# A change to a kernel

A Trainium2 kernel in raw Bass. Each change is traced through the code before it is run; then its result is given, and at the end why.

## The inputs

From the reference program:

~~~python
D_MODEL = 1024
BATCH = 1
SEQ = 1024
DEPTH = 1
GRID_W = 64
CTX_LEN = 256
A_HEADS = 4
A_DQK = 128
A_DV = 256
A_QK_WIDTH = A_HEADS * A_DQK
A_WIDTH = A_HEADS * A_DV
MLSTM_CHUNK = 128
SHORT_CONV_W = 5
B_GROUPS = 4
B_WIDTH = 1024
B_CHUNK = 128
ROWS_PER_CHUNK = B_CHUNK // GRID_W
D_FF = -(-(8 * D_MODEL) // (3 * 256)) * 256
N_MOD = 6
EPS = 1e-6
IN_SIZES = (A_QK_WIDTH, A_QK_WIDTH, A_WIDTH, A_WIDTH, 4 * A_HEADS, B_WIDTH, B_WIDTH, D_MODEL, D_MODEL)
IN_WIDTH = sum(IN_SIZES)
IN_SPLITS = tuple(int(s) for s in np.cumsum(IN_SIZES)[:-1])
kernel_name = 'hybrid_mlstm_gmlp_diffusion_block'
_drawn_inputs = setup_inputs
def setup_inputs(seed: int = 0) -> dict:
    key = jax.random.key(seed)
    ks = jax.random.split(key, 24)
    L, D = DEPTH, D_MODEL
    def nrm(k, shape, scale):
        return jax.random.normal(k, shape, jnp.float32) * scale
    gate_i = nrm(ks[11], (L, 2, A_HEADS), 0.1)
    gate_f = jnp.linspace(3.0, 6.0, A_HEADS, dtype=jnp.float32) + nrm(ks[12], (L, 2, A_HEADS), 0.1)
    gate_b = jnp.stack([gate_i, gate_f], axis=2).reshape(L, 4 * A_HEADS)
    return {
        'x': nrm(ks[0], (BATCH, SEQ, D), 1.0),
        'c': nrm(ks[1], (BATCH, D), 1.0),
        'ctx': nrm(ks[2], (BATCH, CTX_LEN, D), 1.0),
        'c_ctx': nrm(ks[3], (D,), 1.0),
        'w_ada': nrm(ks[4], (L, D, N_MOD * D), 0.5 * D ** -0.5),
        'b_ada': nrm(ks[5], (L, N_MOD * D), 0.02),
        'norm1_g': 1.0 + nrm(ks[6], (L, D), 0.1),
        'norm2_g': 1.0 + nrm(ks[7], (L, D), 0.1),
        'w_in': nrm(ks[8], (L, D, IN_WIDTH), D ** -0.5),
        'conv_w': nrm(ks[9], (L, SHORT_CONV_W, 2 * A_QK_WIDTH), SHORT_CONV_W ** -0.5),
        'conv_b': nrm(ks[10], (L, 2 * A_QK_WIDTH), 0.02),
        'gate_b': gate_b,
        'head_g': 1.0 + nrm(ks[13], (L, A_HEADS, A_DV), 0.1),
        'vnorm_g': 1.0 + nrm(ks[14], (L, B_WIDTH), 0.1),
        'w_spatial': nrm(ks[15], (L, B_GROUPS, B_CHUNK, B_CHUNK), 0.5 * B_CHUNK ** -0.5),
        'b_spatial': 1.0 + nrm(ks[16], (L, B_GROUPS, B_CHUNK), 0.1),
        'w_pa': nrm(ks[17], (L, A_WIDTH, D), A_WIDTH ** -0.5),
        'w_pb': nrm(ks[18], (L, B_WIDTH, D), B_WIDTH ** -0.5),
        'w_out': nrm(ks[19], (L, D, D), D ** -0.5),
        'w_ff1': nrm(ks[20], (L, D, D_FF), D ** -0.5),
        'w_ff3': nrm(ks[21], (L, D, D_FF), D ** -0.5),
        'w_ff2': nrm(ks[22], (L, D_FF, D), D_FF ** -0.5),
        'final_g': 1.0 + nrm(ks[23], (D,), 0.1),
    }
def setup_inputs(seed=0):
    import zlib
    import numpy as np
    out = dict(_drawn_inputs(seed))
    spreads = {}
    factors = {'ctx': 6.6,
     'c_ctx': 3.809,
     'b_ada': 2.676,
     'norm1_g': 3.007,
     'conv_b': 64.0,
     'head_g': 5.695,
     'vnorm_g': 8.0,
     'b_spatial': 4.552,
     'norm2_g': 4.788}
    for name, (base, spread) in spreads.items():
        noise = np.random.default_rng([zlib.crc32(name.encode()), seed]).standard_normal(out[name].shape)
        drawn = base * np.exp(spread * noise) if base else spread * noise
        out[name] = __import__('jax').numpy.asarray(drawn.astype(out[name].dtype))
    for name, factor in factors.items():
        out[name] = (out[name] * factor).astype(out[name].dtype)
    return out
~~~

## The kernel

This version passes the check below. Parts that the changes do not touch are left out, as marked.

~~~python
from contextlib import ExitStack
import concourse.bass as bass
from concourse import mybir
F32 = mybir.dt.float32
F32R = mybir.dt.float32r
I32 = mybir.dt.int32
ALU = mybir.AluOpType
ACT = mybir.ActivationFunctionType
AX = mybir.AxisListType.X
ds = bass.ds
P = 128
D = 1024
KT = D // P
NLAT, NCTX = 1024, 256
LT, CT = NLAT // P, NCTX // P
TT = LT + CT
HALF = 512
HEADS, DQK, DV = 4, 128, 256
L = 128
DFF = 2816
CW = 256
NFB = DFF // CW
EPS = 1e-6
TAPS = 5
GM = 40
PAD = TAPS // 2
CQ, CK, CV, CO, CG, CU, CVB, CGA, CGB = 0, 512, 1024, 2048, 3072, 3088, 4112, 5136, 6160
NEG = -1.0e30
DVA = DV + 2
QSCALE = 0.25 * DQK ** -0.5
N_H, N_V, N_U, N_PB, N_PA, N_O, N_F = 0, 12, 16, 20, 28, 36, 40
T_H, T_V, T_U, T_PB, T_PA, T_O, T_X, T_F = 0, 40, 56, 64, 80, 88, 104, 112
HT = 10
FT = 12
A, B, C = 0, 1, 2
LINKS_H, LINKS_U = 76, 4
MAGIC = float(0x5F3759DF)
def tile_of(direction, j):
    if direction == 0:
        return j
    return CT - 1 - j if j < CT else TT + CT - 1 - j
class Chain:
    def __init__(self, eng, semaphore):
        self.eng, self.sem, self.base, self.i, self.per, self.n = eng, semaphore, 0, 0, 0, 0
    def link(self, instruction):
        self.n += 1
        instruction.then_inc(self.sem, 1)
        self.eng.wait_ge(self.sem, self.i * self.per + (self.base + self.n))
    def enter(self, i, per):
        self.base, self.n, self.i, self.per = self.base + self.n, 0, i, per
    def leave(self, passes):
        assert self.n == self.per, (self.n, self.per)
        self.base, self.n, self.i, self.per = self.base + passes * self.per, 0, 0, 0
def build(nc, x, c, ctx, c_ctx, w_ada, b_ada, norm1_g, norm2_g, w_in, conv_w, conv_b, gate_b, head_g,
          vnorm_g, w_spatial, b_spatial, w_pa, w_pb, w_out, w_ff1, w_ff3, w_ff2, final_g, out):
    def rows_first(w):
        return w.rearrange("o (k p) n -> (o p) k n", p=P)
# ... lines 58 to 61 left out
    ya_dram = nc.dram_tensor("ya_dram", [P, KT, NLAT], F32, kind="Internal").ap()
    es = ExitStack()
    with es:
        def sb(name, shape, dt=F32, stack=es):
            return stack.enter_context(nc.sbuf_tensor(name, shape, dt))
        def sem(name):
            return es.enter_context(nc.semaphore(name))
        ident = sb("ident", [P, P])
        one1 = sb("one1", [P, 1])
        gb8 = sb("gb8", [8, 2])
        cols = sb("cols", [P, P])
        cols2 = sb("cols2", [P, 16])
        csil = sb("csil", [P, 2, KT])
        mod = sb("mod", [P, 6, KT])
        b1 = sb("b1", [P, 2, 2 * KT])
        a1 = sb("a1", [P, 2, KT])
        a2 = sb("a2", [P, KT])
        note = sb("note", [P, 17])
        rs = sb("rs", [P, 4, 16])
        R_hi = sb("R_hi", [P, KT, NLAT], F32R)
        with ExitStack() as tmp:
            rows1 = sb("rows1", [P, P], stack=tmp)
            rows2 = sb("rows2", [16, P], stack=tmp)
# ... lines 85 to 92 left out
        with ExitStack() as sH:
# ... lines 94 to 101 left out
            with ExitStack() as s1:
                mask = sb("mask", [P, 2, L], stack=s1)
                G5 = sb("G5", [P, 5, 8, TT], stack=s1)
# ... lines 105 to 114 left out
                kT = sb("kT", [P, TT * P], stack=s1)
                WB = sb("WB", [P, 2, NLAT], stack=s1)
# ... lines 117 to 120 left out
                with ExitStack() as s2:
                    frow = sb("frow", [8, TT * P], stack=s2)
                    lrow = sb("lrow", [8, TT * P], stack=s2)
                    urow = sb("urow", [8, TT * P], stack=s2)
                    brow = sb("brow", [8, TT * P], stack=s2)
                    mrow = sb("mrow", [8, TT * P], stack=s2)
                    mpv = sb("mpv", [8, TT + 1], stack=s2)
                    dg8 = sb("dg8", [8, 2, 8, TT], stack=s2)
                    zer = sb("zer", [8, L], stack=s2)
                    ones8 = sb("ones8", [8, P], stack=s2)
                    revr = kT
                kw = sb("kw", [P, 2, TT, DQK], stack=s1)
                Hh = sb("Hh", [P, LT, DV], stack=s1)
                sgo = sb("sgo", [P, 2, NLAT], stack=s1)
        with ExitStack() as sU:
            with ExitStack() as s3:
                V = sb("V", [P, LT, D], stack=s3)
# ... lines 138 to 140 left out
                xs = sb("xs", [P, LT, D], stack=s4)
# ... lines 142 to 159 left out
            fg = sb("fg", [P, D], stack=sF)
            with ExitStack() as s7:
                xn = sb("xn", [P, LT, D], stack=s7)
# ... lines 163 to 170 left out
        PD = [es.enter_context(nc.psum_tensor(f"PD{s}", [P, 2 * HALF], F32)) for s in range(2)]
        PM = es.enter_context(nc.psum_tensor("PM", [P, 4 * HALF], F32))
        consts = sem("consts")
        vec_in = sem("vec_in")
# ... lines 175 to 180 left out
        tile_done = sem("tile_done")
        slot_free = [sem(f"slot_free{s}") for s in range(2)]
# ... lines 183 to 185 left out
        vecT = sem("vecT")
# ... lines 187 to 204 left out
        gates_mm = sem("gates_mm")
        sig_arg = sem("sig_arg")
        sig_ln = sem("sig_ln")
        row_ready = sem("row_ready")
        gcol_done = sem("gcol_done")
        exp_arg = sem("exp_arg")
        g5_ready = sem("g5_ready")
# ... lines 212 to 257 left out
        x2_in = sem("x2_in")
        gB_mm = sem("gB_mm")
        xn2_ready = sem("xn2_ready")
        h2_hi = sem("h2_hi")
        h2_lo = sem("h2_lo")
        sa_ready = sem("sa_ready")
        f_hi_d = sem("f_hi_d")
        f_lo_d = sem("f_lo_d")
        fg_in = sem("fg_in")
        g2_ready = sem("g2_ready")
        w2_scaled = sem("w2_scaled")
        o_ready = sem("o_ready")
        out_done = sem("out_done")
        block = es.enter_context(nc.Block())
        @block.sync
        def _(sp):
            for t in range(TT):
                src = ctx_t[:, t, :] if t < CT else x_t[:, t - CT, :]
                sp.dma_start(xtok[:, t, :], src).then_inc(x_in[t], 16)
            for k in range(KT):
                if k >= 4:
                    sp.wait_ge(ada_mm, k - 3)
                sp.dma_start(ada_raw[k % 4][:, :], ada_v[:, k, 0:2 * D]).then_inc(ada_in[k % 4], 16)
            def load(n, *sources):
                for half in range(2):
                    for view, col, width in sources:
                        sp.lower_ap_dma(view[:, 4 * half:4 * half + 4, ds(col, width)])
                    sp.wait_ge(w_ready[half], n + 1)
                    at = 0
                    for view, col, width in sources:
                        dst = raw[half][:, :].rearrange("p (k n) -> p k n", k=4)[:, :, at:at + width]
                        sp.dma_start(dst, view[:, 4 * half:4 * half + 4, ds(col, width)])\
                            .then_inc(raw_in[half], 16)
                        at += width
            def load_rows(n, block_no):
                for half in range(2):
                    sp.lower_ap_dma(f2_v[:, ds(block_no * 2 + half, 1), :])
                    sp.wait_ge(w_ready[half], n + 1)
                    dst = raw[half][:, :].rearrange("p (o n) -> p o n", o=1)
                    sp.dma_start(dst, f2_v[:, ds(block_no * 2 + half, 1), :]).then_inc(raw_in[half], 16)
            def load_qk(h):
                load(h * 3, (win_v, h * DQK + CQ, DQK), (win_v, h * DQK + CK, DQK))
            def load_v(h):
                load(h * 3 + 1, (win_v, h * DV + CV, CW))
            def load_o(h):
                load(h * 3 + 2, (win_v, h * DV + CO, CW))
            def spill_ya(h):
                sp.lower_ap_dma(ya_dram[:, ds(h * 2, 2), :])
                sp.wait_ge(pm_free, h * 2 + 4)
                sp.dma_start(ya_dram[:, ds(h * 2, 2), :], sgo[:, :, :]).then_inc(spill, 16)
# ... lines 308 to 339 left out
            load(N_F + 4 + 3 * last, (f3_v, (last + 1) * CW, CW))
            load_rows(N_F + 5 + 3 * last, last + 1)
            for t in range(LT):
                sp.wait_ge(o_ready, t + 1)
                sp.dma_start(out_t[:, t, :], xs[:, t, :]).then_inc(out_done, 16)
            sp.wait_ge(out_done, 16 * LT)
        @block.gpsimd
        def _(pool):
            own = Chain(pool, pool_own)
            own.link(nc.gpsimd.memset(ident[:, :], 0.0))
            nc.gpsimd.affine_select(out=ident[:, :], in_=ident[:, :], compare_op=ALU.not_equal, fill=1.0,
                                    base=0, pattern=[[-1, P]], channel_multiplier=1).then_inc(consts, 1)
            for at, v in ((0, c), (8, c_ctx.rearrange("(o n) -> o n", o=1)), (16, norm1_g), (24, norm2_g)):
                pool.dma_start(rows1[at:at + KT, :], v.rearrange("o (k p) -> (o k) p", p=P)).then_inc(vec_in, 16)
            pool.dma_start(rows1[32:80, :], b_ada.rearrange("o (k p) -> (o k) p", p=P)).then_inc(vec_in, 16)
            pool.dma_start(rows1[80:88, :], conv_b.rearrange("o (k p) -> (o k) p", p=P)).then_inc(vec_in, 16)
            pool.dma_start(rows1[88:128, :], conv_w.rearrange("o m (k p) -> (o m k) p", p=P)).then_inc(vec_in, 16)
            pool.dma_start(rows2[0:8, :], head_g.rearrange("o h (k p) -> (o h k) p", p=P)).then_inc(vec_in, 16)
            pool.dma_start(rows2[8:16, :], vnorm_g.rearrange("o (k p) -> (o k) p", p=P)).then_inc(vec_in, 16)
            pool.dma_start(wg[:, :, :], win_v[:, :, CG:CG + 16]).then_inc(gate_in, 16)
            for d in range(2):
                for kind in range(2):
                    at = 8 * d + 4 * kind
                    pool.dma_start(gb8[4 * d:4 * d + 4, kind:kind + 1],
                                  gate_b[:, at:at + 4].rearrange("o (h e) -> (o h) e", e=1)).then_inc(gate_in, 16)
            nc.gpsimd.memset(one1[:, :], 1.0).then_inc(consts, 1)
            nc.gpsimd.memset(wgz[:, :, :, :], 0.0).then_inc(consts, 1)
            credits = 0
            for s, count in ((w_ready[0], 1), (w_ready[1], 1), (spill, 1), (ada2_used, 4),
                             (sv_done, 2), (yb_ready, 2), (ga_th, 2), (ga_used, 1),
                             (slot_free[0], 1), (slot_free[1], 1)):
                for _ in range(count):
                    nc.gpsimd.memset(note[:, credits:credits + 1], 0.0).then_inc(s, 1)
                    credits += 1
            pool.wait_ge(h_lo, 2 * KT)
            pool.wait_ge(gates_mm, 1)
            nc.gpsimd.memset(zer[:, :], 0.0).then_inc(consts, 1)
            nc.gpsimd.memset(ones8[:, :], 1.0).then_inc(consts, 1)
            nc.gpsimd.memset(mpv[:, :], 0.0).then_inc(consts, 1)
            own.link(nc.gpsimd.memset(mask[:, :, :], 0.0))
            for d, sign in ((0, 1), (1, -1)):
# ... lines 381 to 383 left out
            for pad in (slice(0, PAD), slice(PAD + NLAT, 2 * PAD + NLAT)):
                nc.gpsimd.memset(work[:, :, pad], 0.0).then_inc(consts, 1)
            for pad in (slice(0, PAD), slice(PAD + NCTX, 2 * PAD + NCTX)):
                nc.gpsimd.memset(kcraw[:, pad], 0.0).then_inc(consts, 1)
            nc.gpsimd.memset(vaug[:, :, DV:DVA], 1.0).then_inc(consts, 1)
            with pool.Fori(0, HEADS) as h:
                pool.wait_ge(wb_ready, h + 1)
                pool.wait_ge(qk_ready, h * 2 + 2)
                for d in range(2):
                    nc.gpsimd.tensor_tensor(WB[:, d, :], WB[:, d, :], qT[:, :], ALU.mult)\
# ... lines 394 to 404 left out
            with pool.Fori(0, 4) as i:
                for k in range(KT):
                    pool.wait_ge(ada2_used, i * KT + (k + 1))
                    pool.dma_start(ada2[k % 4][:, :], ada_v[:, k, ds(i * D + 2 * D, D)])\
                        .then_inc(ada2_in[k % 4], 16)
            pool.wait_ge(tile_done, T_PA)
            for k in range(KT):
                pool.dma_start(ya_raw[:, :, k, :], ya_dram[:, k, :].rearrange("p (c t) -> p c t", t=P))\
                    .then_inc(ya_in[k], 16)
            pool.wait_ge(tile_done, T_O)
            for t in range(LT):
                pool.dma_start(xs[:, t, :], x_t[:, t, :]).then_inc(x2_in, 16)
            pool.dma_start(fg[:, :], final_g.rearrange("(o n) -> o n", o=1).to_broadcast([P, D]))\
                .then_inc(fg_in, 16)
            pool.wait_ge(g2_ready, 1)
            def scale_w2(n):
                for half in range(2):
                    pool.wait_ge(raw_in[half], n * 16 + 96)
                    nc.gpsimd.tensor_tensor(raw[half][:, :], raw[half][:, :], g2B[:, :], ALU.mult)\
                        .then_inc(w2_scaled, 1)
            with pool.Fori(0, NFB - 1) as r:
                scale_w2(r * 3 + (N_F + 3))
            scale_w2(N_F + 3 * NFB - 1)
        @block.scalar
        def _(act):
            own = Chain(act, act_own)
            def split_hi(raw_at, buf, free=None, scaled=None):
                if free is not None:
                    act.wait_ge(tile_done, free)
                for half in range(2):
                    if scaled is None:
                        act.wait_ge(raw_in[half], raw_at)
                    else:
                        act.wait_ge(w2_scaled, scaled + half)
                    nc.scalar.activation(whi[buf][:, half * 4 * CW:(half + 1) * 4 * CW], raw[half][:, :],
                                         ACT.Copy).then_inc(hi_done, 1)
            def split_next(n, buf, free, scaled=None):
                split_hi(n * 16 + 96, buf, free, scaled)
            for t in range(TT):
                if t == 8:
                    act.wait_ge(cols_ready, 1)
                    nc.scalar.activation(cth[:, :], cols[:, 0:2 * KT], ACT.Tanh, scale=0.5).then_inc(cth_ready, 1)
                act.wait_ge(x_in[t], 16)
                own.link(nc.scalar.activation(xnT[:, 0, 0:D], xtok[:, t, :], ACT.Square,
# ... lines 449 to 454 left out
            act.wait_ge(wgz_ready, 4)
            nc.scalar.activation(wg_hi[:, :, :, :], wgz[:, :, :, :], ACT.Copy).then_inc(wg_hi_done, 1)
            act.wait_ge(mod1_ready, 1)
            act.wait_ge(xT_read[1], TT // 2)
# ... lines 459 to 482 left out
            with act.Fori(0, HEADS) as h:
                T = h * HT + T_H
# ... lines 485 to 493 left out
                def v_out(n):
                    s = (3 + n) % 2
                    act.wait_ge(tile_done, T + (4 + n))
                    nc.scalar.activation(vaug[:, 2 * n:2 * n + 2, 0:DV],
                                         PD[s][:, :].rearrange("p (t n) -> p t n", t=2)[:, :, 0:DV],
                                         ACT.Copy).then_inc(slot_free[s], 1)
# ... lines 500 to 589 left out
            def m_hi(k):
                act.wait_ge(slot_free[k % 2], (T_PA + k) // 2 + 2)
                nc.scalar.activation(R_hi[:, k, :], Mb[:, k, :], ACT.Copy, scale=0.5).then_inc(m_hi_d, 1)
            def gates_a(i, last):
                for m in range(2):
                    act.wait_ge(ga_done, i * 2 + (m + 1))
                    act.wait_ge(ga_used, i * 2 + (m + 1))
                    nc.scalar.activation(sg[:, :], PM[:, m * NLAT:(m + 1) * NLAT], ACT.Tanh, scale=0.5)\
                        .then_inc(ga_th, 1)
                split_next(i * 2 + (N_PA + 2), A, None)
                if last:
                    for k in range(KT):
                        m_hi(k)
                split_next(i * 2 + (N_PA + 3), B, i * 2 + (T_PA + 2))
# ... lines 604 to 608 left out
            for t in range(LT):
                T = T_O + 12 + t // 2
                act.wait_ge(slot_free[T % 2], T // 2 + 2)
                own.link(nc.scalar.activation(junkF[:, :], xs[:, t, :], ACT.Square, accum_out=rs[:, 0, t:t + 1]))
            split_next(N_F + 1, B, T_O + 16)
            for k in range(KT):
                act.wait_ge(slot_free[k % 2], (T_X + k) // 2 + 2)
                nc.scalar.activation(R_hi[:, k, :], hT[k % 2][:, :], ACT.Copy).then_inc(h2_hi, 1)
            def silu_out(free, m):
                act.wait_ge(tile_done, free)
                nc.scalar.activation(sa[:, m, :], PD[m][:, :], ACT.Silu).then_inc(slot_free[m], 1)
            def f_split(count, m):
                act.wait_ge(slot_free[m], count)
                nc.scalar.activation(f_hi[:, m, :], sa[:, m, :], ACT.Copy).then_inc(f_hi_d, 1)
            silu_out(T_F + 1, 0)
            silu_out(T_F + 2, 1)
# ... lines 625 to 627 left out
            def ffn(r, last):
                T = r * FT + (T_F + 4)
                n = r * 3 + (N_F + 3)
                split_next(n, C, T - 2, r * 2 + 1)
                for m in range(2):
                    act.wait_ge(f_lo_d, r * 2 + (m + 1))
                    silu_out(T + (m + 1), m)
                split_next(n + 1, B, T)
                if not last:
                    split_next(n + 2, A, T + 2)
                for m in range(2):
                    f_split(r * 6 + (T_F // 2 + 9), m)
            with act.Fori(0, NFB - 2) as r:
                ffn(r, False)
            ffn(NFB - 2, True)
            split_next(N_F + 3 * NFB - 1, C, T_F + 4 + FT * (NFB - 2) + 10, 2 * NFB - 1)
            for t in range(LT):
                act.wait_ge(slot_free[t % 2], (T_F + 4 + FT * (NFB - 1) + t) // 2 + 2)
                own.link(nc.scalar.activation(junkF[:, :], xs[:, t, :], ACT.Square, accum_out=rs[:, 0, t:t + 1]))
        @block.vector
        def _(dve):
            own = Chain(dve, dve_own)
            v = nc.vector
            def rsqrt(n, count, first=0):
                s, a, y, t = (rs[:, k, first:n] for k in range(4))
                own.link(v.tensor_scalar(a, s, 1.0 / count, EPS, ALU.mult, ALU.add))
                own.link(v.tensor_scalar(t.bitcast(I32), a.bitcast(I32), 1, None, ALU.logical_shift_right))
                own.link(v.tensor_scalar(y.bitcast(I32), t.bitcast(I32), -1.0, MAGIC, ALU.mult, ALU.add))
                for _ in range(3):
                    own.link(v.tensor_tensor(t, y, y, ALU.mult))
                    own.link(v.tensor_tensor(t, t, a, ALU.mult))
                    own.link(v.tensor_scalar(t, t, -0.5, 1.5, ALU.mult, ALU.add))
                    own.link(v.tensor_tensor(y, y, t, ALU.mult))
            def split_lo(n, buf, halves=(0, 1)):
                for half in halves:
                    at = slice(half * 4 * CW, (half + 1) * 4 * CW)
                    dve.wait_ge(hi_done, n * 2 + (half + 1))
                    v.tensor_tensor(wlo[buf][:, at], raw[half][:, :], whi[buf][:, at].bitcast(F32),
                                    ALU.subtract).then_inc(w_ready[half], 1)
# ... lines 667 to 707 left out
            def h_float(k, s):
                at = k * TT * P + (0 if s == 0 else NLAT)
                dst = h32[:, at:at + (NLAT if s == 0 else NCTX)]
                if s == 0 and k % 2 == 0:
                    v.tensor_scalar(dst, xnT[:, k, NCTX:], a1[:, 0, k:k + 1], b1[:, 0, k:k + 1],
                                    ALU.mult, ALU.add).then_inc(h_ready, 1)
                return dst
# ... lines 715 to 748 left out
                v.tensor_tensor(dg8[:, k, :, :], ident[0:8, 0:8].unsqueeze(2).to_broadcast([8, 8, TT]),
                                vals.unsqueeze(1).to_broadcast([8, 8, TT]), ALU.mult)
            v.tensor_scalar(nM[:, :], mrow[:, NCTX:], -1.0, None, ALU.mult)
            own.link(v.tensor_tensor(brow[:, :], brow[:, :], mrow[:, :], ALU.add))
            own.link(v.tensor_copy(nMr[:, :], nM[:, NLAT - 1::-1]))
            v.tensor_copy(revr[0:8, 0:NCTX], urow[:, NCTX - 1::-1])
            v.tensor_copy(revr[0:8, NCTX:], urow[:, TT * P - 1:NCTX - 1:-1])
            v.tensor_copy(mrow[:, 0:NCTX], brow[:, NCTX - 1::-1])
            v.tensor_copy(mrow[:, NCTX:], brow[:, TT * P - 1:NCTX - 1:-1]).then_inc(row_ready, 1)
            dve.wait_ge(gcol_done, 1)
            for k, g in ((0, 0), (1, 2)):
                v.tensor_copy(G5[:, g, :, :], PM[:, 80 * k:80 * k + 80].rearrange("p (t r) -> p r t", r=8))
            for k, g in ((0, 4), (1, 3)):
                on_all = PM[:, 160 + 80 * k:240 + 80 * k].rearrange("p (r j) -> p r j", j=TT)
                v.tensor_copy(G5[:, g, 0:4, :], on_all[:, 0:4, :])
# ... lines 764 to 767 left out
            own.link(v.tensor_tensor(G5[:, 1, :, :], G5[:, 0, :, :], G5[:, 4, :, :], ALU.subtract))
            v.tensor_tensor(G5[:, 4, :, :], G5[:, 3, :, :], G5[:, 4, :, :], ALU.subtract).then_inc(exp_arg, 1)
            dve.wait_ge(g5_ready, 3)
            dve.wait_ge(consts, 13)
# ... lines 772 to 783 left out
                def conv(dst, src, which, width):
                    own.link(v.tensor_scalar(dst, src[:, 0:width], cwh[:, which, 1:2], cwh[:, which, 0:1],
                                             ALU.mult, ALU.add))
                    for m in range(1, TAPS):
                        i = v.scalar_tensor_tensor(out=dst, in0=src[:, m:m + width],
                                                   scalar=cwh[:, which, m + 1:m + 2], in1=dst,
                                                   op0=ALU.mult, op1=ALU.add)
                        if m < TAPS - 1:
                            own.link(i)
                    i.then_inc(conv_done, 1)
# ... lines 794 to 943 left out
            def m_lo(k):
                dve.wait_ge(m_hi_d, k + 1)
                v.scalar_tensor_tensor(out=R_lo[:, k, :], in0=Mb[:, k, :], scalar=0.5,
                                       in1=R_hi[:, k, :].bitcast(F32), op0=ALU.mult, op1=ALU.subtract)\
                    .then_inc(m_ready, 1)
# ... lines 949 to 973 left out
            def residual(at, T, p):
                src = PD[p % 2][:, :].rearrange("p (t n) -> p t n", t=2)[:, :, 0:CW]
                dst = xs[:, 2 * p:2 * p + 2, ds(at, CW)]
                dve.wait_ge(tile_done, T + 1)
                own.link(v.tensor_tensor(src, src, sg[:, ds(at, CW)].unsqueeze(1).to_broadcast([P, 2, CW]),
                                         ALU.mult))
                v.tensor_tensor(dst, src, dst, ALU.add).then_inc(slot_free[p % 2], 1)
            def norm2(first, end):
                dve.wait_ge(act_own, TT + 1 + HEADS * LT + LT + end)
                rsqrt(end, D, first)
                for t in range(first, end):
                    v.tensor_scalar(xn[:, t, :], xs[:, t, :], rs[:, 2, t:t + 1], None, ALU.mult)\
                        .then_inc(xn2_ready, 1)
            for n in range(4):
                for p in range(4):
# ... lines 989 to 995 left out
            norm2(4, LT)
            split_lo(N_F + 1, B)
            for k in range(KT + 1):
                if k < KT:
                    dve.wait_ge(tile_done, T_X + k + 1)
                    if k >= 2:
                        dve.wait_ge(h2_lo, k - 1)
                    v.tensor_scalar(hT[k % 2][:, :], PD[k % 2][:, :], a2[:, k:k + 1], mod[:, 3, k:k + 1],
                                    ALU.mult, ALU.add).then_inc(slot_free[k % 2], 1)
                if k >= 1:
                    dve.wait_ge(h2_hi, k)
                    v.tensor_tensor(R_lo[:, k - 1, :], hT[(k - 1) % 2][:, :], R_hi[:, k - 1, :].bitcast(F32),
                                    ALU.subtract).then_inc(h2_lo, 1)
            def gate_out(tile, free, m):
                dve.wait_ge(slot_free[m], free)
                dve.wait_ge(tile_done, tile)
                v.tensor_tensor(sa[:, m, :], PD[m][:, :], sa[:, m, :], ALU.mult).then_inc(slot_free[m], 1)
            def f_lo_out(count, m):
                dve.wait_ge(f_hi_d, count)
                v.tensor_tensor(f_lo[:, m, :], sa[:, m, :], f_hi[:, m, :].bitcast(F32), ALU.subtract)\
                    .then_inc(f_lo_d, 1)
# ... lines 1017 to 1021 left out
            def accumulate(tile, t):
                dve.wait_ge(tile_done, tile)
                v.tensor_tensor(xs[:, t, :], PD[t % 2][:, :], xs[:, t, :], ALU.add).then_inc(slot_free[t % 2], 1)
            def ffn(r, last):
                T = r * FT + (T_F + 4)
                n = r * 3 + (N_F + 3)
                split_lo(n, C)
                for t in range(LT):
                    accumulate(T + (3 + t), t)
                    if t in (1, 3):
                        split_lo(n + 1, B, (t // 2,))
                if not last:
                    split_lo(n + 2, A)
                for m in range(2):
                    gate_out(T + (11 + m), r * 6 + (T_F // 2 + 4), m)
                for m in range(2):
                    f_lo_out(r * 2 + (m + 3), m)
# ... lines 1039 to 1041 left out
            split_lo(N_F + 3 * NFB - 1, C)
            dve.wait_ge(fg_in, 16)
            for t in range(LT):
                accumulate(T_F + 4 + FT * (NFB - 1) + t + 1, t)
                if t in (4, 6, LT - 1):
                    first, end = {4: (0, 4), 6: (4, 6), LT - 1: (6, LT)}[t]
                    dve.wait_ge(act_own, TT + 1 + HEADS * LT + 2 * LT + end)
                    rsqrt(end, D, first)
                    for u in range(first, end):
                        v.scalar_tensor_tensor(out=xs[:, u, :], in0=xs[:, u, :], scalar=rs[:, 2, u:u + 1],
                                               in1=fg[:, :], op0=ALU.mult, op1=ALU.mult).then_inc(o_ready, 1)
        @block.tensor
        def _(pe):
            mm = nc.tensor.matmul
            def ready(n, half):
                pe.wait_ge(w_ready[half], n + 2)
            def halves(src, k):
                if src is Y_hi or src is Y_lo:
                    return [src[:, 4 * e:4 * e + 4, k, :] for e in range(2)]
                if src is ctx_hi or src is ctx_lo:
                    return [src[:, k, :]]
                return [src[:, k, e * HALF:(e + 1) * HALF] for e in range(2)]
            def channels(s, n, buf, m, hi, lo, tile_wait=None, dst=None, done=tile_done):
                w = [q[buf][:, :].rearrange("p (k n) -> p k n", k=KT)[:, :, m * P:(m + 1) * P]
                     for q in (whi, wlo)]
                width = NCTX if hi is ctx_hi else HALF
                dst = PD[s] if dst is None else dst
                for k in range(KT):
                    if k % 4 == 0:
                        ready(n, k // 4)
                    if tile_wait is not None:
                        tile_wait(k)
                    for step, (wk, src) in enumerate(((w[0], hi), (w[0], lo), (w[1], hi))):
                        for e, part in enumerate(halves(src, k)):
                            i = mm(dst[:, e * HALF:e * HALF + width], wk[:, k, :], part,
                                   start=(k == 0 and step == 0), stop=(k == KT - 1 and step == 2))
                i.then_inc(done, 1)
            def tokens(s, n, buf, hi, lo, tiles, wait=None):
                w = [q[buf][:, :].rearrange("p (k n) -> p k n", k=KT) for q in (whi, wlo)]
                for e, t in enumerate(tiles):
                    at = slice(t * P, (t + 1) * P)
                    for k in range(KT):
                        if k % 4 == 0:
                            ready(n, k // 4)
                        if wait is not None:
                            wait(k)
                        for step, (src, wk) in enumerate(((hi, w[0]), (hi, w[1]), (lo, w[0]))):
                            i = mm(PD[s][:, e * HALF:e * HALF + CW], src[:, k, at], wk[:, k, :],
                                   start=(k == 0 and step == 0), stop=(k == KT - 1 and step == 2))
                i.then_inc(tile_done, 1)
            pe.wait_ge(consts, 2)
            pe.wait_ge(vec_in, 16 * 9)
            nc.tensor.transpose(PM[:, 0:P], rows1[:, :], ident[:, :])
            nc.tensor.transpose(PM[:, P:P + 16], rows2[:, :], ident[0:16, 0:16]).then_inc(vecT, 1)
            def x_transposed(t):
                pe.wait_ge(xn_ready, t + 1)
                if t >= 2:
                    pe.wait_ge(xT_read[t % 2], t // 2)
                for k in range(KT):
                    i = nc.tensor.transpose(PD[t % 2][:, k * P:(k + 1) * P], xtok[:, t, k * P:(k + 1) * P],
                                            ident[:, :])
                i.then_inc(xT_done, 1)
            def ada_rows(k):
                pe.wait_ge(csil_ready, 1)
                pe.wait_ge(ada_in[k % 4], k // 4 * 16 + 16)
                for e in range(4):
                    i = mm(PM[0:2, e * HALF:(e + 1) * HALF], csil[:, :, k],
                           ada_raw[k % 4][:, e * HALF:(e + 1) * HALF], start=(k == 0), stop=(k == KT - 1))
                i.then_inc(ada_mm, 1)
            for t in range(4):
                x_transposed(t)
            for k in range(3):
                ada_rows(k)
                x_transposed(4 + 2 * k)
                x_transposed(5 + 2 * k)
# ... lines 1117 to 1138 left out
            for m in range(2):
                pe.wait_ge(slot_free[m], 1)
                channels(m, N_H, A, m, R_hi, R_lo)
            pe.wait_ge(row_ready, 1)
            for kind, (fwd, bwd) in enumerate(((urow, revr), (brow, mrow))):
                for t in range(TT):
                    for d, rows in ((0, fwd), (1, bwd)):
                        at = 80 * kind + 8 * t + 4 * d
                        mm(PM[:, at:at + 4], rows[0:8, t * P:(t + 1) * P], ident[0:8, 4 * d:4 * d + 4],
                           start=True, stop=True)
            mm(PM[:, 160:320], ones8[:, :], dg8[:, :, :, :].rearrange("p k r j -> p (k r j)"),
               start=True, stop=True).then_inc(gcol_done, 1)
            def head(h, last):
                def free(c):
                    pe.wait_ge(slot_free[c % 2], h * 5 + (c // 2 + 1))
# ... lines 1154 to 1230 left out
            def free(T):
                pe.wait_ge(slot_free[T % 2], T // 2 + 1)
# ... lines 1233 to 1274 left out
            def broadcast_gate(which, at):
                for k in range(KT):
                    last = mm(PM[:, at + k * P:at + (k + 1) * P], mod[:, which, k:k + 1].to_broadcast([P, P]),
                              ident[:, :], start=True, stop=True)
                last.then_inc(gB_mm, 1)
            with pe.Fori(0, 4) as i:
# ... lines 1281 to 1283 left out
                for m in range(2):
                    pe.wait_ge(slot_free[m], i + (T_PA // 2 + 1))
                    channels(m, i * 2 + (N_PA + 1), B, m, Y_hi, Y_lo,
                             (lambda k: pe.wait_ge(ya_ready, k + 1)) if m == 0 else None)
            pe.wait_ge(mod_ready, 1)
            pe.wait_ge(ga_th, KT + 2)
            broadcast_gate(2, 0)
            with pe.Fori(0, 2) as i:
                for cc in range(2):
                    for p in range(4):
                        pe.wait_ge(slot_free[p % 2], i * 4 + (T_O // 2 + 2 * cc + p // 2 + 1))
                        tokens(p % 2, i * 2 + (N_O + cc), cc, R_hi, R_lo, (2 * p, 2 * p + 1),
                               (lambda k: pe.wait_ge(m_ready, k + 1)) if cc + p == 0 else None)
            broadcast_gate(5, 0)
            for t in range(LT):
                pe.wait_ge(xn2_ready, t + 1)
            for k in range(KT):
                free(T_X + k)
                for t in range(LT):
                    last = nc.tensor.transpose(PD[k % 2][:, t * P:(t + 1) * P], xn[:, t, k * P:(k + 1) * P],
                                               ident[:, :])
                last.then_inc(tile_done, 1)
            def down(T, n):
                w = [q[C][:, :].rearrange("p (k n) -> p k n", k=2) for q in (whi, wlo)]
# ... lines 1308 to 1339 left out
_NAMES = ['x', 'c', 'ctx', 'c_ctx', 'w_ada', 'b_ada', 'norm1_g', 'norm2_g', 'w_in', 'conv_w', 'conv_b', 'gate_b',
          'head_g', 'vnorm_g', 'w_spatial', 'b_spatial', 'w_pa', 'w_pb', 'w_out', 'w_ff1', 'w_ff3', 'w_ff2',
          'final_g']
def kernel(**inputs):
# ... lines 1344 to 1348 left out
    for name in _NAMES:
        a = np.ascontiguousarray(inputs[name])
        arrays[f"in_{name}"] = a
        aps.append(nc.dram_tensor(f"in_{name}", a.shape, mybir.dt.from_np(a.dtype), kind="ExternalInput").ap())
    out = nc.dram_tensor("out_x", (1, NLAT, D), F32, kind="ExternalOutput").ap()
# ... lines 1354 to 1357 left out
~~~

## The check

Each version is built for the chip and then run in the instruction-level simulator with its race detector on. The run must end, and the outputs must be finite and agree with the reference within bounds. A version can fail by a data race, a semaphore race, a deadlock, NaN or inf, wrong values, a read of memory that it has not written, or a refusal by the build. The simulator fills memory that was never written with NaN and refuses most reads of bytes that still belong to an earlier tile.

## Change 1, to the kernel above

~~~diff
--- before.py
+++ after.py
@@ -69,6 +69,7 @@
         ident = sb("ident", [P, P])
         one1 = sb("one1", [P, 1])
         gb8 = sb("gb8", [8, 2])
+        gsel = sb("gsel", [P, 16])
         cols = sb("cols", [P, P])
         cols2 = sb("cols2", [P, 16])
         csil = sb("csil", [P, 2, KT])
@@ -128,7 +129,7 @@
                     dg8 = sb("dg8", [8, 2, 8, TT], stack=s2)
                     zer = sb("zer", [8, L], stack=s2)
                     ones8 = sb("ones8", [8, P], stack=s2)
-                    revr = kT
+                    gstk = kT
                 kw = sb("kw", [P, 2, TT, DQK], stack=s1)
                 Hh = sb("Hh", [P, LT, DV], stack=s1)
                 sgo = sb("sgo", [P, 2, NLAT], stack=s1)
@@ -205,6 +206,7 @@
         gates_mm = sem("gates_mm")
         sig_arg = sem("sig_arg")
         sig_ln = sem("sig_ln")
+        stk_zero = sem("stk_zero")
         row_ready = sem("row_ready")
         gcol_done = sem("gcol_done")
         exp_arg = sem("exp_arg")
@@ -258,6 +260,7 @@
         x2_in = sem("x2_in")
         gB_mm = sem("gB_mm")
         xn2_ready = sem("xn2_ready")
+        xn2_act = sem("xn2_act")
         h2_hi = sem("h2_hi")
         h2_lo = sem("h2_lo")
         sa_ready = sem("sa_ready")
@@ -265,15 +268,28 @@
         f_lo_d = sem("f_lo_d")
         fg_in = sem("fg_in")
         g2_ready = sem("g2_ready")
+        rs_ready = sem("rs_ready")
         w2_scaled = sem("w2_scaled")
+        x_scaled = sem("x_scaled")
+        o_pool = sem("o_pool")
         o_ready = sem("o_ready")
         out_done = sem("out_done")
         block = es.enter_context(nc.Block())
         @block.sync
         def _(sp):
+            def load_vectors():
+                for at, v in ((0, c), (8, c_ctx.rearrange("(o n) -> o n", o=1)), (16, norm1_g), (24, norm2_g)):
+                    sp.dma_start(rows1[at:at + KT, :], v.rearrange("o (k p) -> (o k) p", p=P)).then_inc(vec_in, 16)
+                sp.dma_start(rows1[32:80, :], b_ada.rearrange("o (k p) -> (o k) p", p=P)).then_inc(vec_in, 16)
+                sp.dma_start(rows1[80:88, :], conv_b.rearrange("o (k p) -> (o k) p", p=P)).then_inc(vec_in, 16)
+                sp.dma_start(rows1[88:128, :], conv_w.rearrange("o m (k p) -> (o m k) p", p=P)).then_inc(vec_in, 16)
+                sp.dma_start(rows2[0:8, :], head_g.rearrange("o h (k p) -> (o h k) p", p=P)).then_inc(vec_in, 16)
+                sp.dma_start(rows2[8:16, :], vnorm_g.rearrange("o (k p) -> (o k) p", p=P)).then_inc(vec_in, 16)
             for t in range(TT):
                 src = ctx_t[:, t, :] if t < CT else x_t[:, t - CT, :]
                 sp.dma_start(xtok[:, t, :], src).then_inc(x_in[t], 16)
+                if t == 3:
+                    load_vectors()
             for k in range(KT):
                 if k >= 4:
                     sp.wait_ge(ada_mm, k - 3)
@@ -340,7 +356,10 @@
             load(N_F + 4 + 3 * last, (f3_v, (last + 1) * CW, CW))
             load_rows(N_F + 5 + 3 * last, last + 1)
             for t in range(LT):
-                sp.wait_ge(o_ready, t + 1)
+                if t < 6:
+                    sp.wait_ge(o_pool, t + 1)
+                else:
+                    sp.wait_ge(o_ready, t - 5)
                 sp.dma_start(out_t[:, t, :], xs[:, t, :]).then_inc(out_done, 16)
             sp.wait_ge(out_done, 16 * LT)
         @block.gpsimd
@@ -349,13 +368,6 @@
             own.link(nc.gpsimd.memset(ident[:, :], 0.0))
             nc.gpsimd.affine_select(out=ident[:, :], in_=ident[:, :], compare_op=ALU.not_equal, fill=1.0,
                                     base=0, pattern=[[-1, P]], channel_multiplier=1).then_inc(consts, 1)
-            for at, v in ((0, c), (8, c_ctx.rearrange("(o n) -> o n", o=1)), (16, norm1_g), (24, norm2_g)):
-                pool.dma_start(rows1[at:at + KT, :], v.rearrange("o (k p) -> (o k) p", p=P)).then_inc(vec_in, 16)
-            pool.dma_start(rows1[32:80, :], b_ada.rearrange("o (k p) -> (o k) p", p=P)).then_inc(vec_in, 16)
-            pool.dma_start(rows1[80:88, :], conv_b.rearrange("o (k p) -> (o k) p", p=P)).then_inc(vec_in, 16)
-            pool.dma_start(rows1[88:128, :], conv_w.rearrange("o m (k p) -> (o m k) p", p=P)).then_inc(vec_in, 16)
-            pool.dma_start(rows2[0:8, :], head_g.rearrange("o h (k p) -> (o h k) p", p=P)).then_inc(vec_in, 16)
-            pool.dma_start(rows2[8:16, :], vnorm_g.rearrange("o (k p) -> (o k) p", p=P)).then_inc(vec_in, 16)
             pool.dma_start(wg[:, :, :], win_v[:, :, CG:CG + 16]).then_inc(gate_in, 16)
             for d in range(2):
                 for kind in range(2):
@@ -373,6 +385,7 @@
                     credits += 1
             pool.wait_ge(h_lo, 2 * KT)
             pool.wait_ge(gates_mm, 1)
+            nc.gpsimd.memset(gstk[:, :], 0.0).then_inc(stk_zero, 1)
             nc.gpsimd.memset(zer[:, :], 0.0).then_inc(consts, 1)
             nc.gpsimd.memset(ones8[:, :], 1.0).then_inc(consts, 1)
             nc.gpsimd.memset(mpv[:, :], 0.0).then_inc(consts, 1)
@@ -425,6 +438,10 @@
             with pool.Fori(0, NFB - 1) as r:
                 scale_w2(r * 3 + (N_F + 3))
             scale_w2(N_F + 3 * NFB - 1)
+            pool.wait_ge(fg_in, 16)
+            for t in range(6):
+                pool.wait_ge(x_scaled, t + 1)
+                nc.gpsimd.tensor_tensor(xs[:, t, :], xs[:, t, :], fg[:, :], ALU.mult).then_inc(o_pool, 1)
         @block.scalar
         def _(act):
             own = Chain(act, act_own)
@@ -441,7 +458,7 @@
             def split_next(n, buf, free, scaled=None):
                 split_hi(n * 16 + 96, buf, free, scaled)
             for t in range(TT):
-                if t == 8:
+                if t == 7:
                     act.wait_ge(cols_ready, 1)
                     nc.scalar.activation(cth[:, :], cols[:, 0:2 * KT], ACT.Tanh, scale=0.5).then_inc(cth_ready, 1)
                 act.wait_ge(x_in[t], 16)
@@ -610,8 +627,18 @@
                 T = T_O + 12 + t // 2
                 act.wait_ge(slot_free[T % 2], T // 2 + 2)
                 own.link(nc.scalar.activation(junkF[:, :], xs[:, t, :], ACT.Square, accum_out=rs[:, 0, t:t + 1]))
+            act.wait_ge(rs_ready, 1)
+            for t in (4, 5):
+                nc.scalar.activation(xn[:, t, :], xs[:, t, :], ACT.Copy, scale=rs[:, 2, t:t + 1])\
+                    .then_inc(xn2_act, 1)
             split_next(N_F + 1, B, T_O + 16)
             for k in range(KT):
+                if k % 2 == 1:
+                    if k >= 2:
+                        act.wait_ge(h2_lo, k - 1)
+                    act.wait_ge(tile_done, T_X + k + 1)
+                    nc.scalar.activation(hT[1][:, :], PD[1][:, :], ACT.Identity, scale=a2[:, k:k + 1],
+                                         bias=mod[:, 3, k:k + 1]).then_inc(slot_free[1], 1)
                 act.wait_ge(slot_free[k % 2], (T_X + k) // 2 + 2)
                 nc.scalar.activation(R_hi[:, k, :], hT[k % 2][:, :], ACT.Copy).then_inc(h2_hi, 1)
             def silu_out(free, m):
@@ -641,9 +668,17 @@
                 ffn(r, False)
             ffn(NFB - 2, True)
             split_next(N_F + 3 * NFB - 1, C, T_F + 4 + FT * (NFB - 2) + 10, 2 * NFB - 1)
+            def scale_out(count, tiles):
+                act.wait_ge(rs_ready, count)
+                for t in tiles:
+                    nc.scalar.activation(xs[:, t, :], xs[:, t, :], ACT.Copy, scale=rs[:, 2, t:t + 1])\
+                        .then_inc(x_scaled, 1)
             for t in range(LT):
                 act.wait_ge(slot_free[t % 2], (T_F + 4 + FT * (NFB - 1) + t) // 2 + 2)
                 own.link(nc.scalar.activation(junkF[:, :], xs[:, t, :], ACT.Square, accum_out=rs[:, 0, t:t + 1]))
+                if t == 4:
+                    scale_out(2, range(0, 4))
+            scale_out(3, (4, 5))
         @block.vector
         def _(dve):
             own = Chain(dve, dve_own)
@@ -749,15 +784,20 @@
                 v.tensor_tensor(dg8[:, k, :, :], ident[0:8, 0:8].unsqueeze(2).to_broadcast([8, 8, TT]),
                                 vals.unsqueeze(1).to_broadcast([8, 8, TT]), ALU.mult)
             v.tensor_scalar(nM[:, :], mrow[:, NCTX:], -1.0, None, ALU.mult)
-            own.link(v.tensor_tensor(brow[:, :], brow[:, :], mrow[:, :], ALU.add))
+            dve.wait_ge(stk_zero, 1)
+            own.link(v.tensor_tensor(gstk[64:72, :], brow[:, :], mrow[:, :], ALU.add))
             own.link(v.tensor_copy(nMr[:, :], nM[:, NLAT - 1::-1]))
-            v.tensor_copy(revr[0:8, 0:NCTX], urow[:, NCTX - 1::-1])
-            v.tensor_copy(revr[0:8, NCTX:], urow[:, TT * P - 1:NCTX - 1:-1])
-            v.tensor_copy(mrow[:, 0:NCTX], brow[:, NCTX - 1::-1])
-            v.tensor_copy(mrow[:, NCTX:], brow[:, TT * P - 1:NCTX - 1:-1]).then_inc(row_ready, 1)
+            v.tensor_copy(gstk[0:8, :], urow[:, :])
+            for at, src in ((32, urow), (96, gstk[64:72, :])):
+                v.tensor_copy(gstk[at:at + 8, 0:NCTX], src[:, NCTX - 1::-1])
+                v.tensor_copy(gstk[at:at + 8, NCTX:], src[:, TT * P - 1:NCTX - 1:-1])
+            for n, at in enumerate((0, 36, 64, 100)):
+                i = v.tensor_copy(gsel[:, 4 * n:4 * n + 4], ident[:, at:at + 4])
+            i.then_inc(row_ready, 1)
             dve.wait_ge(gcol_done, 1)
             for k, g in ((0, 0), (1, 2)):
-                v.tensor_copy(G5[:, g, :, :], PM[:, 80 * k:80 * k + 80].rearrange("p (t r) -> p r t", r=8))
+                v.tensor_copy(G5[:, g, :, :],
+                              PM[:, 0:160].rearrange("p (t r) -> p r t", r=16)[:, 8 * k:8 * k + 8, :])
             for k, g in ((0, 4), (1, 3)):
                 on_all = PM[:, 160 + 80 * k:240 + 80 * k].rearrange("p (r j) -> p r j", j=TT)
                 v.tensor_copy(G5[:, g, 0:4, :], on_all[:, 0:4, :])
@@ -981,6 +1021,9 @@
             def norm2(first, end):
                 dve.wait_ge(act_own, TT + 1 + HEADS * LT + LT + end)
                 rsqrt(end, D, first)
+                if first == 4:
+                    v.tensor_copy(note[:, 0:1], rs[:, 2, 4:5]).then_inc(rs_ready, 1)
+                    first = 6
                 for t in range(first, end):
                     v.tensor_scalar(xn[:, t, :], xs[:, t, :], rs[:, 2, t:t + 1], None, ALU.mult)\
                         .then_inc(xn2_ready, 1)
@@ -996,7 +1039,7 @@
             norm2(4, LT)
             split_lo(N_F + 1, B)
             for k in range(KT + 1):
-                if k < KT:
+                if k < KT and k % 2 == 0:
                     dve.wait_ge(tile_done, T_X + k + 1)
                     if k >= 2:
                         dve.wait_ge(h2_lo, k - 1)
@@ -1047,6 +1090,9 @@
                     first, end = {4: (0, 4), 6: (4, 6), LT - 1: (6, LT)}[t]
                     dve.wait_ge(act_own, TT + 1 + HEADS * LT + 2 * LT + end)
                     rsqrt(end, D, first)
+                    if t != LT - 1:
+                        v.tensor_copy(note[:, t:t + 1], rs[:, 2, first:first + 1]).then_inc(rs_ready, 1)
+                        continue
                     for u in range(first, end):
                         v.scalar_tensor_tensor(out=xs[:, u, :], in0=xs[:, u, :], scalar=rs[:, 2, u:u + 1],
                                                in1=fg[:, :], op0=ALU.mult, op1=ALU.mult).then_inc(o_ready, 1)
@@ -1090,9 +1136,6 @@
                                    start=(k == 0 and step == 0), stop=(k == KT - 1 and step == 2))
                 i.then_inc(tile_done, 1)
             pe.wait_ge(consts, 2)
-            pe.wait_ge(vec_in, 16 * 9)
-            nc.tensor.transpose(PM[:, 0:P], rows1[:, :], ident[:, :])
-            nc.tensor.transpose(PM[:, P:P + 16], rows2[:, :], ident[0:16, 0:16]).then_inc(vecT, 1)
             def x_transposed(t):
                 pe.wait_ge(xn_ready, t + 1)
                 if t >= 2:
@@ -1110,6 +1153,10 @@
                 i.then_inc(ada_mm, 1)
             for t in range(4):
                 x_transposed(t)
+                if t == 0:
+                    pe.wait_ge(vec_in, 16 * 9)
+                    nc.tensor.transpose(PM[:, 0:P], rows1[:, :], ident[:, :])
+                    nc.tensor.transpose(PM[:, P:P + 16], rows2[:, :], ident[0:16, 0:16]).then_inc(vecT, 1)
             for k in range(3):
                 ada_rows(k)
                 x_transposed(4 + 2 * k)
@@ -1140,12 +1187,8 @@
                 pe.wait_ge(slot_free[m], 1)
                 channels(m, N_H, A, m, R_hi, R_lo)
             pe.wait_ge(row_ready, 1)
-            for kind, (fwd, bwd) in enumerate(((urow, revr), (brow, mrow))):
-                for t in range(TT):
-                    for d, rows in ((0, fwd), (1, bwd)):
-                        at = 80 * kind + 8 * t + 4 * d
-                        mm(PM[:, at:at + 4], rows[0:8, t * P:(t + 1) * P], ident[0:8, 4 * d:4 * d + 4],
-                           start=True, stop=True)
+            for t in range(TT):
+                mm(PM[:, 16 * t:16 * t + 16], gstk[:, t * P:(t + 1) * P], gsel[:, :], start=True, stop=True)
             mm(PM[:, 160:320], ones8[:, :], dg8[:, :, :, :].rearrange("p k r j -> p (k r j)"),
                start=True, stop=True).then_inc(gcol_done, 1)
             def head(h, last):
@@ -1295,8 +1338,8 @@
                         tokens(p % 2, i * 2 + (N_O + cc), cc, R_hi, R_lo, (2 * p, 2 * p + 1),
                                (lambda k: pe.wait_ge(m_ready, k + 1)) if cc + p == 0 else None)
             broadcast_gate(5, 0)
-            for t in range(LT):
-                pe.wait_ge(xn2_ready, t + 1)
+            pe.wait_ge(xn2_ready, LT - 2)
+            pe.wait_ge(xn2_act, 2)
             for k in range(KT):
                 free(T_X + k)
                 for t in range(LT):
~~~

### Trace

1. The hunks, in order.
- `gsel` [P,16] F32 is added, 64 bytes a partition.
- Alias `revr = kT` becomes `gstk = kT`.
- Semaphores `stk_zero`, `xn2_act`, `rs_ready`, `x_scaled`, `o_pool` are added.
- The nine vector loads move from pool to SP, after x tile 3.
- SP's output waits become `o_pool` for t<6 and `o_ready` for the rest.
- Pool zeroes all of `gstk`, and at the end multiplies xs tiles 0..5 by `fg`.
- ACT computes `cth` at t==7 instead of 8, scales xn tiles 4 and 5, makes odd `hT`, and scales xs tiles 0..5.
- DVE builds `gstk` and `gsel`, reads PM in a new layout, and drops the work given to ACT and pool.
- PE moves the rows transposes after `x_transposed(0)`, replaces 40 matmuls by 10, and changes the xn2 waits.

2. Vector loads. SP issues four loads in the `at, v` loop plus five more: nine, 16 each, 144 in total. PE waits `16 * 9` before reading `rows1` and `rows2`. Bytes 0..127 of rows1 are covered: 0-32, 32-80, 80-88, 88-128; rows2 has 0-8 and 8-16. These are plain copies, so the SP queue may carry them. Their waits on pool were none. The totals match.

3. Does the moved transpose make a cycle? PE now runs `x_transposed(0)` first, which needs `xn_ready` 1, then `vecT`. If the DVE waited for `vecT` before preparing tile 0, PE and DVE would block each other. The DVE order (lines 667-707) is left out. ACT's own printed code asks `cols_ready` only at t==7, so ACT does Squares 0..6 without it. If DVE published `cols_ready` only after using Square 7, ACT would also block. No printed line shows either placement. This stays an unproved risk.

4. `csil` and PE: `ada_rows(0)` comes after `x_transposed(3)`, and `vecT` precedes both, so the cols path is signalled before PE waits for `csil_ready`. The PM columns 0..143 are overwritten by `ada_rows(0)` only after that wait, as before the change; the moved transposes write PM, while x transposes write PD, different banks.

5. `gstk` writers. Pool memsets 128 x 1280 after `h_lo` at 16 and `gates_mm` 1, then increments `stk_zero`. Could the memset hit a live earlier buffer? It uses all partitions of kT where DVE used 8. The same two waits already guard whole-partition pool writes to `mask` and `work` in the same stack; the exact overlaid names are left out. `h_lo` covers all sixteen h splits and `gates_mm` the gate product. No printed reader of the earlier stack comes later.
   DVE executes `dve.wait_ge(stk_zero, 1)` before its first write, so the zeroing comes first. Pool does not wait on anything later of DVE's row phase in the printed lines, so there is no cycle visible there.

6. The DVE row block. `gstk[64:72] = brow + mrow`: both inputs start at partition 0, one quadrant, and the output starts at 64. It is linked, so the later read `gstk[64:72, :]` into 96 is safe. Rows 0..7 = urow, 32..39 = urow reversed, 64..71 = b+m, 96..103 = its reverse. Reversed parts: 255 down to 0 fills 256 columns; 1279 down to 256 fills 1024. `mrow` is read by `nM` and the sum and is no longer overwritten.
   The `gsel` copies start at ident columns 0, 36, 64, 100, four columns each. Block n=1 selects rows 36..39, the backward rows 4..7 of the reversed set; n=3 selects 100..103, likewise. The last copy carries `row_ready`; DVE is a strict FIFO, and these outputs are read on PE only behind that increment.

7. The matmul. lhsT `gstk[:, t*P:(t+1)*P]` is [128,128], rhs `gsel` [128,16], output [128,16] at 16t. t=0 writes 0..15, t=5 80..95, t=9 144..159; the dg8 matmul starts at 160. All stay in bank 0. Each is `start=True, stop=True`, so clearing bits of the bank loses no partial sum. Rows not written by DVE are zero, so no NaN enters the 128-row sum, and a finite value times a zero selector gives zero.
   Old column: 80*kind + 8t + 4d. New: 16t + 8*kind + 4d. The reader takes `"p (t r) -> p r t", r=16` with rows 8k..8k+7, which gives [P,8,10] as `G5[:, g]` needs. The layouts agree.
   kT is later reused by the heads; PE's reads end at `gcol_done`, and DVE waits for it before the G5 work, then `g5_ready`.

8. norm2. Is `xn2_ready` reached? Six are needed: tiles 0..3 from the earlier calls (989-995, left out) and 6,7 from `norm2(4, LT)`. ACT supplies two through `xn2_act`. `rsqrt(8, D, 4)` is linked throughout before the note copy increments `rs_ready` to 1. ACT has already finished all eight Squares, which DVE's `act_own` wait requires. DVE's copy to `note` writes column 0, set much earlier by pool; DVE has waited `consts` 13, whose later pool increments follow that memset. ACT writes xn 4,5 after `rs_ready`, hence after the DVE waits that preceded it.

9. Odd hT on ACT. k=1: wait `tile_done` T_X+2, write hT[1], increment slot_free[1]; then wait for (105)//2+2 = 54 and copy. k=3: waits `h2_lo` 2, which DVE gives at its k=2 trip after `h2_hi` 2. PE's `free(T_X+3)` needs slot_free[1] 54, given by ACT at k=1. k=7: waits `h2_lo` 6, from DVE's k=6 trip (subtract of tile 5). DVE even trips: k=6 waits `h2_lo` 5, given at its k=5 trip. There is no loop. At any count slot_free[1] has just one pending source, so no wait is ambiguous. The scale is `a2`, the bias `mod[:,3]`, both [P,1] operands, and the Trainium skill lets ACTIVATE take scale and bias as per-partition operands.

10. Final tiles. DVE: after accumulate 4 it waits four Squares, runs rsqrt on 0..3, `rs_ready` 2. ACT: after Square 4 waits 2, scales 0..3. Square 4 needs only accumulate 4, already done, so no cycle. DVE then accumulates 5,6, waits six Squares; ACT does 5. `rs_ready` 3. DVE accumulates 7 and waits eight; ACT does 6,7 before `scale_out(3, (4, 5))`. DVE ends with tiles 6,7: `o_ready` 2.
   Squares write rs[:,0,t], other columns than the rsqrt running beside them. `scale_out` increments `x_scaled`, not `act_own`, so the chain counts hold.

11. Pool tail: `fg_in` 16, then `x_scaled` 1..6 in ACT's order 0,1,2,3,4,5, multiply, `o_pool` 1..6. SP waits 1..6, then o_ready 1 and 2, matching the two DVE increments. xs tile t has Square, scale, multiply, store in a waited sequence. `ACT.Copy` with a [P,1] scale uses the same ACTIVATE operand; nothing printed forbids it.

12. Weighing. Layout, counts and the final handoffs agree. The riskiest new access is pool's full-height memset of `gstk` over kT, closed by `pool.wait_ge(h_lo, 2 * KT)` with `gates_mm`, and by `stk_zero` toward DVE. The largest remaining danger is the unseen place of DVE's `vecT` wait against `x_transposed(0)` and ACT's t==7; a fault there would be a deadlock. The printed lines show no fault, so a pass is expected.

Verdict before the run: it passes the check (chance of passing: 77 in 100).

### Result

The version passed the check.

## Why change 1 passed

A near version failed with a semaphore race:

~~~text
SemaphoreRace: PE (I-6955) waits for semaphore $214 xn2_ready >= 5, which can be met by DVE (I-3145) (incremented it to 5) and also by Activation (I-1379) (incremented it to 7), Activation (I-1380) (incremented it to 8): on hardware the wait may pass after either.
~~~

From that version to this one:

~~~diff
--- before.py
+++ after.py
@@ -261,4 +261,5 @@
         gB_mm = sem("gB_mm")
         xn2_ready = sem("xn2_ready")
+        xn2_act = sem("xn2_act")
         h2_hi = sem("h2_hi")
         h2_lo = sem("h2_lo")
@@ -630,5 +631,5 @@
             for t in (4, 5):
                 nc.scalar.activation(xn[:, t, :], xs[:, t, :], ACT.Copy, scale=rs[:, 2, t:t + 1])\
-                    .then_inc(xn2_ready, 1)
+                    .then_inc(xn2_act, 1)
             split_next(N_F + 1, B, T_O + 16)
             for k in range(KT):
@@ -1338,6 +1339,6 @@
                                (lambda k: pe.wait_ge(m_ready, k + 1)) if cc + p == 0 else None)
             broadcast_gate(5, 0)
-            for t in range(LT):
-                pe.wait_ge(xn2_ready, t + 1)
+            pe.wait_ge(xn2_ready, LT - 2)
+            pe.wait_ge(xn2_act, 2)
             for k in range(KT):
                 free(T_X + k)
~~~

The easiest place to break is the handoff of `xn` to PE, now written by two engines. In `norm2` DVE sets `first = 6` after `rs_ready`, so it increments `xn2_ready` for tiles 0 to 3 and 6, 7: six times. ACT scales tiles 4 and 5.

In the near version ACT also incremented `xn2_ready`. Nothing orders its two increments against DVE's for tiles 6 and 7, since all follow `rs_ready`. The message says so: PE's wait for `xn2_ready >= 5` can be met by DVE (to 5) or by Activation (to 7 and 8). The rule, taken from the message, is that a wait must not be one that an increment it did not count can meet, when that increment is ordered neither after the wait nor after the increments that the wait counted.

Here ACT uses `.then_inc(xn2_act, 1)`. `pe.wait_ge(xn2_ready, LT - 2)` asks for 6, DVE's full count, and `pe.wait_ge(xn2_act, 2)` asks for ACT's full count. Each semaphore has one incrementing engine, and both waits stand before the transposes.

In the near version the loop also ended at 8, all eight increments, before any transpose, so by the code its data was likely complete; not run on a chip.

The trace in hindsight. The forecast was right. Step 8 decided it: six from DVE on `xn2_ready`, two from ACT on `xn2_act`, with the wait at 6. It recounts correctly, but it never says why the counts are on separate semaphores, and step 12 named another access as the riskiest. Step 2 is false in one word: it says bytes 0..127 of `rows1` are covered, but `rows1[at:at + KT, :]` and the slices up to `rows1[88:128, :]` count rows, each P values wide; its total of 144 stands. Step 3 rested on left-out lines and left a deadlock open; the run ended, which settles that for the simulator. Steps 4, 5 and 8 also leaned on left-out lines: the reads of `cols`, the overlaid buffer names and the earlier `norm2` calls. The pass shows no fault there under the check and settles nothing about the chip.

To carry over. When part of a loop's tiles moves to another engine, check whether both engines increment one semaphore that a consumer waits on at intermediate counts, with nothing to order an increment that the wait does not count after the wait or after those it counts; if so, one cure is to give each engine its own and wait for its full count.
